# A change to a kernel

A Trainium2 kernel in Tile for eight cores. Each change is traced through the code before it is run; then its result is given, and at the end why.

## The inputs

From the reference program:

~~~python
D_MODEL = 1024
BATCH = 1
SEQ = 1024
DEPTH = 1
CHUNK = 64
N_META = 16
EPS = 1e-6
POOL_GROUPS = 4
POOL_WINDOWS = (2, 4, 8, 16)
POOL_WIDTH = D_MODEL // 4
POOL_GDIM = POOL_WIDTH // POOL_GROUPS
CONV_WIDTH = D_MODEL // 4
CONV_KSIZE = 31
FOX_HEADS = 8
FOX_HEAD_DIM = 64
FOX_WIDTH = FOX_HEADS * FOX_HEAD_DIM
Q_BLOCK = 128
N_BRANCH = 3
IN_SPLITS = (POOL_WIDTH, CONV_WIDTH, CONV_WIDTH, FOX_WIDTH, FOX_WIDTH, FOX_WIDTH, FOX_HEADS, N_BRANCH * D_MODEL)
N_IN = sum(IN_SPLITS)
N_GROUPS = 4
EXPERTS_PER_GROUP = 4
N_EXPERTS = N_GROUPS * EXPERTS_PER_GROUP
TOP_K = 2
EXPERT_HIDDEN = D_MODEL // 4
kernel_name = "hybrid_pool_conv_fox_hmoe_meta"
_drawn_inputs = setup_float32
def setup_float32(seed: int = 0) -> dict:
    key = jax.random.key(0)
    ks = jax.random.split(key, 32)
    f32 = jnp.float32
    nrm = lambda k, shape, s: (jax.random.normal(k, shape, f32) * s).astype(f32)
    D = D_MODEL
    return {
        "x": nrm(ks[0], (BATCH, SEQ, D), 1.0),
        "meta": nrm(ks[1], (N_META, D), 1.0),
        "norm1_g": 1.0 + nrm(ks[2], (DEPTH, D), 0.02),
        "w_in": nrm(ks[3], (DEPTH, D, N_IN), D ** -0.5),
        "b_forget": jax.random.uniform(ks[4], (DEPTH, FOX_HEADS), f32, 1.0, 6.0),
        "pool_w": nrm(ks[5], (DEPTH, POOL_GROUPS, POOL_GDIM, POOL_GDIM), POOL_GDIM ** -0.5),
        "pool_b": nrm(ks[6], (DEPTH, POOL_GROUPS, POOL_GDIM), 0.01),
        "pool_scale": 1.0 + nrm(ks[7], (DEPTH, POOL_WIDTH), 0.1),
        "conv_w": nrm(ks[8], (DEPTH, CONV_KSIZE, CONV_WIDTH), CONV_KSIZE ** -0.5),
        "conv_b": nrm(ks[9], (DEPTH, CONV_WIDTH), 0.01),
        "conv_ln_g": 1.0 + nrm(ks[10], (DEPTH, CONV_WIDTH), 0.02),
        "conv_ln_b": nrm(ks[11], (DEPTH, CONV_WIDTH), 0.01),
        "w_out_a": nrm(ks[12], (DEPTH, POOL_WIDTH, D), POOL_WIDTH ** -0.5),
        "w_out_b": nrm(ks[13], (DEPTH, CONV_WIDTH, D), CONV_WIDTH ** -0.5),
        "w_out_c": nrm(ks[14], (DEPTH, FOX_WIDTH, D), FOX_WIDTH ** -0.5),
        "w_o": nrm(ks[15], (DEPTH, D, D), D ** -0.5),
        "norm2_g": 1.0 + nrm(ks[16], (DEPTH, D), 0.02),
        "router_g": nrm(ks[17], (DEPTH, D, N_GROUPS), D ** -0.5),
        "router_g_b": nrm(ks[18], (DEPTH, N_GROUPS), 0.01),
        "router_e": nrm(ks[19], (DEPTH, D, N_EXPERTS), D ** -0.5),
        "router_e_b": nrm(ks[20], (DEPTH, N_EXPERTS), 0.01),
        "exp_w1": nrm(ks[21], (DEPTH, N_EXPERTS, D, EXPERT_HIDDEN), D ** -0.5),
        "exp_w3": nrm(ks[22], (DEPTH, N_EXPERTS, D, EXPERT_HIDDEN), D ** -0.5),
        "exp_w2": nrm(ks[23], (DEPTH, N_EXPERTS, EXPERT_HIDDEN, D), EXPERT_HIDDEN ** -0.5),
        "final_g": 1.0 + nrm(ks[24], (D,), 0.02),
    }
def setup_float32(seed=0):
    import zlib
    import numpy as np
    out = dict(_drawn_inputs(seed))
    spreads = {}
    factors = {'norm1_g': 2.754,
     'pool_b': 23.799,
     'conv_b': 5.543,
     'conv_ln_g': 16.46,
     'conv_ln_b': 32.451,
     'router_g_b': 20.557,
     'router_e_b': 43.311,
     'final_g': 8.083,
     'norm2_g': 6.217}
    for name, (base, spread) in spreads.items():
        noise = np.random.default_rng([zlib.crc32(name.encode()), seed]).standard_normal(out[name].shape)
        drawn = base * np.exp(spread * noise) if base else spread * noise
        out[name] = __import__('jax').numpy.asarray(drawn.astype(out[name].dtype))
    for name, factor in factors.items():
        out[name] = (out[name] * factor).astype(out[name].dtype)
    return out
def setup_inputs():
    return {k: jnp.asarray(v).astype(jnp.bfloat16) for k, v in setup_float32(0).items()}
~~~

## The kernel

This version passes the check below.

~~~python
import numpy as np
import concourse.bass as bass
import concourse.tile as tile
from concourse import mybir
F32 = mybir.dt.float32
BF = mybir.dt.bfloat16
HF = mybir.dt.float16
ALU = mybir.AluOpType
ACT = mybir.ActivationFunctionType
AX = mybir.AxisListType
GROUPS = [list(range(8))]
EPS = 1e-6
CAP = 64
LIM = CAP
NEG = -1e30
def input_shard_spec():
    return {}
def kernel(tc, ins, outs):
    nc = tc.nc
    out = outs[0]
    from contextlib import ExitStack
    with ExitStack() as es:
        P = es.enter_context(tc.sbuf_pool(name="sb", bufs=1))
        PR = es.enter_context(tc.sbuf_pool(name="rot", bufs=2))
        psA = es.enter_context(tc.psum_pool(name="psA", bufs=2))
        psB = es.enter_context(tc.psum_pool(name="psB", bufs=2))
        psC = es.enter_context(tc.psum_pool(name="psC", bufs=2))
        def T(shape, dt, name, tag=None):
            return P.tile(shape, dt, name=name, tag=tag or name)
        def A2(dt=F32):
            n = 1024 if dt == F32 else 2048
            return psA.tile([128, n], dt, name="pa", tag="pa")
        def B1(dt=F32):
            n = 512 if dt == F32 else 1024
            return psB.tile([128, n], dt, name="pb", tag="pb")
        def C1(dt=F32):
            n = 512 if dt == F32 else 1024
            return psC.tile([128, n], dt, name="pc", tag="pc")
        mm = nc.tensor.matmul
        V, S, G = nc.vector, nc.scalar, nc.gpsimd
        pid = nc.sync.partition_id()
        x = ins["x"]
        w_in = ins["w_in"]
        id_f = T([128, 128], F32, "id_f")
        id_b = T([128, 128], BF, "id_b")
        id_h = T([128, 128], HF, "id_h")
        tri = T([128, 128], F32, "tri")
        stri = T([128, 128], BF, "stri")
        cmask = T([128, 128], BF, "cmask")
        cmaskT = T([128, 128], BF, "cmaskT")
        ones_f = T([128, 128], F32, "ones_f")
        iota = T([128, CAP], F32, "iota")
        mhalf = T([128, 9], F32, "mhalf")
        V.memset(ones_f[:], 1.0)
        V.memset(cmask[:], 0.0)
        V.memset(cmaskT[:], 0.0)
        V.memset(mhalf[:], -0.5)
        ebase = T([128, 9], F32, "ebase")
        V.memset(ebase[:], float(np.e))
        lnw = T([128, 1], F32, "lnw")
        S.activation(lnw[:], ones_f[:, 0:1], ACT.Ln)
        G.affine_select(out=id_f[:], in_=ones_f[:], pattern=[[-1, 128]], compare_op=ALU.is_equal, fill=0.0, base=0, channel_multiplier=1)
        V.tensor_copy(id_b[:], id_f[:])
        V.tensor_copy(id_h[:], id_f[:])
        SYNC = mybir.DependencyInfo(mybir.DependencyClass.Sync, mybir.DependencyReason.DATA)
        chain = []
        def load(dst, src, depth=2):
            d = nc.sync.dma_start(out=dst, in_=src)
            if len(chain) >= depth:
                tc.add_manual_dep(d.ins, chain[-depth].ins.name, SYNC, reason="paced loads")
            chain.append(d)
            return d
        x_all = T([128, 8, 1024], BF, "x_all", "w_o")
        x_own = T([128, 1024], BF, "x_own")
        x_hal = T([32, 1024], BF, "x_hal")
        x_meta = T([16, 1024], BF, "x_meta")
        hm_src = T([32, 1024], BF, "hm_src")
        hmask = T([32, 2], F32, "hmask")
        stage1 = T([8, 128], BF, "stage1")
        stage = T([128, 128], BF, "stage")
        V.memset(hm_src[:], 0.0)
        m_np = np.zeros((8, 32, 2), np.float32)
        m_np[1:, :, 0] = 1.0
        m_np[0, :, 1] = 1.0
        m_dr = nc.inline_tensor(m_np, name="halo_mask_tab")
        wi = w_in[0].rearrange("(k p) n -> p k n", p=128)
        xv = x[0].rearrange("(s p) f -> p s f", p=128)
        w_own = T([128, 8, 194], BF, "w_own")
        bfo = T([128, 1], BF, "bfo")
        w_ab = T([128, 8, 768], BF, "w_ab")
        w_g = [T([128, 8, 1024], BF, "w_g%d" % i) for i in range(3)]
        S.dma_start(out=stage1[:], in_=ins["norm1_g"][0].rearrange("(c p) -> c p", p=128))
        S.dma_start(out=x_meta[:], in_=ins["meta"][:, :])
        for q in range(3):
            nc.sync.dma_start(out=w_own[:, :, q * 64:(q + 1) * 64], in_=wi[:, :, bass.ds(pid * 64 + 768 + q * 512, 64)])
        with nc.allow_non_contiguous_dma(reason="one forget column"):
            nc.sync.dma_start(out=w_own[:, :, 192:193], in_=wi[:, :, bass.ds(pid + 2304, 1)])
        for q in range(4):
            if q == 2:
                nc.sync.dma_start(out=x_own[:], in_=x[0, bass.ds(pid * 128, 128), :])
                nc.sync.dma_start(out=x_hal[:], in_=x[0, bass.ds((pid * 128 + 992) % 1024, 32), :])
                nc.sync.dma_start(out=hm_src[16:32, :], in_=ins["meta"][:, :])
                nc.sync.dma_start(out=hmask[:], in_=m_dr[bass.ds(pid, 1), :, :].rearrange("a p f -> (a p) f"))
            load(x_all[:, 2 * q:2 * q + 2, :], xv[:, 2 * q:2 * q + 2, :], 9)
        nc.sync.dma_start(out=bfo[:], in_=ins["b_forget"][0, bass.ds(pid, 1)].partition_broadcast(128))
        rb_g = T([128, 20], BF, "rb")
        g2bc = T([128, 1024], BF, "g2bc", "x_meta")
        w_r = T([128, 8, 20], BF, "w_r")
        pw = T([128, 2, 128], BF, "pw")
        V.memset(pw[:], 0.0)
        V.memset(stage[:], 0.0)
        for c in range(2):
            load(w_ab[:, :, c * 384:(c + 1) * 384], wi[:, :, c * 384:(c + 1) * 384])
        wos = T([128, 1024], BF, "wos")
        nc.sync.dma_start(out=wos[:], in_=ins["w_o"][0, bass.ds(pid * 128, 128), :])
        load(w_r[:, :, 0:4], ins["router_g"][0].rearrange("(k p) n -> p k n", p=128))
        load(w_r[:, :, 4:20], ins["router_e"][0].rearrange("(k p) n -> p k n", p=128))
        for g6 in range(6):
            load(w_g[g6 // 2][:, :, (g6 % 2) * 512:(g6 % 2 + 1) * 512], wi[:, :, 2312 + g6 * 512:2312 + (g6 + 1) * 512])
        w_oab = T([128, 2, 2, 1024], BF, "w_oab")
        w_oa, w_ob = w_oab[:, 0], w_oab[:, 1]
        w_oc = T([128, 4, 1024], BF, "w_oc")
        w_o = T([128, 8, 1024], BF, "w_o")
        load(w_oa, ins["w_out_a"][0].rearrange("(k p) n -> p k n", p=128))
        load(w_ob, ins["w_out_b"][0].rearrange("(k p) n -> p k n", p=128))
        load(w_oc[:], ins["w_out_c"][0].rearrange("(k p) n -> p k n", p=128))
        wov = ins["w_o"][0].rearrange("(k p) n -> p k n", p=128)
        load(w_o[:, 0:4], wov[:, 0:4])
        load(w_o[:, 4:8], wov[:, 4:8])
        load(g2bc[:], ins["norm2_g"][0].partition_broadcast(128))
        e13 = T([128, 2, 2, 8, 256], BF, "e13", "w_g0")
        e1, e3 = e13[:, 0], e13[:, 1]
        e2 = T([128, 2, 2, 1024], BF, "e2", "w_oab")
        for e in range(2):
            load(e1[:, e], ins["exp_w1"][0, bass.ds(pid + 8 * e, 1)].rearrange("a (k p) n -> p (a k) n", p=128))
            load(e3[:, e], ins["exp_w3"][0, bass.ds(pid + 8 * e, 1)].rearrange("a (k p) n -> p (a k) n", p=128))
        for e in range(2):
            load(e2[:, e], ins["exp_w2"][0, bass.ds(pid + 8 * e, 1)].rearrange("a (k p) n -> p (a k) n", p=128))
        fgbc = T([128, 1024], BF, "fgbc", "wos")
        load(fgbc[:], ins["final_g"][:].partition_broadcast(128))
        G.affine_select(out=tri[:], in_=ones_f[:], pattern=[[1, 128]], compare_op=ALU.is_ge, fill=0.0, base=0, channel_multiplier=-1)
        G.affine_select(out=cmask[:], in_=cmask[:], pattern=[[-1, 128]], compare_op=ALU.is_ge, fill=NEG, base=0, channel_multiplier=1)
        G.affine_select(out=cmaskT[:], in_=cmaskT[:], pattern=[[1, 128]], compare_op=ALU.is_ge, fill=NEG, base=0, channel_multiplier=-1)
        G.iota(iota[:], pattern=[[1, CAP]], base=1000, channel_multiplier=0, allow_small_or_imprecise_dtypes=True)
        V.tensor_tensor(out=stri[:], in0=tri[:], in1=id_f[:], op=ALU.subtract)
        pwarm = A2()
        for i in range(6):
            mm(pwarm[:, 0:128], id_f[:], id_f[:], start=True, stop=True, skip_group_check=True)
        def warm(n):
            for _ in range(n):
                mm(pwarm[:, 512:1024], id_b[:], id_b[:].unsqueeze(1).to_broadcast([128, 4, 128]), start=True, stop=True, skip_group_check=True)
        def rsqrt(dst, src, n, scale, w=1):
            t = P.tile([128, w], F32, name="rs_t%d" % rsqrt.k)
            rsqrt.k += 1
            V.tensor_scalar(out=t[0:n], in0=src, scalar1=scale, scalar2=EPS, op0=ALU.mult, op1=ALU.add)
            G.tensor_tensor(out=dst, in0=t[0:n], in1=mhalf[0:n, 0:w], op=ALU.pow)
        rsqrt.k = 0
        vecT = T([128, 128], F32, "vecT")
        pv = B1(BF)
        nc.tensor.transpose(pv[:, 0:8], stage1[:], id_b[0:8, 0:8])
        g1T = T([128, 8], F32, "g1T")
        V.tensor_copy(g1T[:], pv[:, 0:8])
        def vec(nme, i):
            if nme == "norm1_g":
                return g1T[:, i:i + 1]
            k = rows[nme] + i
            return vecT[:, k:k + 1]
        wq = T([128, 8, 194], HF, "wq")
        wl = T([128, 8, 128], HF, "wl")
        wt32 = T([128, 8, 193], F32, "wt32", "t1")
        g1b = g1T[:].unsqueeze(2)
        xT = T([128, 8, 1040], BF, "xT")
        junk = T([128, 1024], BF, "junk")
        junk2 = T([128, 1024], BF, "junk2")
        ss = T([128, 12], F32, "ss")
        V.memset(ss[:, 8:9], 1.0)
        rstd_a = T([128, 9], F32, "rstd_a")
        qT = T([97, 1024], HF, "qT")
        kT = T([97, 1040], HF, "kT")
        V.memset(qT[64:96, :], 8.0)
        V.memset(kT[64:96, :], 0.0)
        V.memset(kT[96:97, :], 8.0)
        vt = T([128, 9, 66], HF, "vt")
        V.memset(vt[:, :, 64:66], 1.0)
        rep = T([128, 1040], F32, "rep")
        z = T([128, 9], F32, "z")
        za = T([128, 9], F32, "za")
        zm = T([128, 9], F32, "zm")
        zt = T([128, 9, 2], F32, "zt")
        V.memset(zt[:], 0.0)
        lf = T([128, 9], F32, "lf")
        def xpose(s):
            px = C1(BF) if s % 2 else B1(BF)
            pxv = px[:].rearrange("p (k t) -> p k t", k=8)
            for k in range(8):
                nc.tensor.transpose(pxv[:, k, :], x_all[:, s, k * 128:(k + 1) * 128], id_b[:])
            V.tensor_copy(xT[:, :, s * 128:(s + 1) * 128], pxv)
        def square(s, e):
            if e is S:
                S.activation(junk[:], x_all[:, s, :], ACT.Square, accum_out=ss[:, s:s + 1])
            else:
                e.scalar_tensor_tensor(out=junk2[:], in0=x_all[:, s, :], scalar=1.0, in1=x_all[:, s, :], op0=ALU.mult, op1=ALU.mult,
                                       accum_out=ss[:, s:s + 1])
        pqks = {}
        reps = {}
        def qk_mm(h, c0, c1, i_):
            n = c1 - c0
            if i_ == 0:
                pqks[h] = A2()
            for k in range(8):
                mm(pqks[h][:, 0:n], (wq, wl)[i_][:, k, 0:128], xT[:, k, c0:c1], start=(i_ == 0 and k == 0), stop=(i_ == 1 and k == 7))
        def rep_mm(h, c0, c1):
            prep_ = C1()
            for s in range(c0 // 128, (c1 + 127) // 128):
                n = min(128, c1 - s * 128)
                mm(prep_[:, s * 128 - c0:s * 128 - c0 + n], rstd_a[0:n, s:s + 1].to_broadcast([n, 128]), id_f[0:n, 0:n], start=True, stop=True,
                   skip_group_check=True)
            S.copy(rep[:, c0:c1], prep_[:, 0:c1 - c0])
        def qk_out(h, c0, c1):
            n = c1 - c0
            V.tensor_tensor(out=kT[0:64, c0:c1], in0=pqks[h][64:128, 0:n], in1=rep[64:128, c0:c1], op=ALU.mult)
            if h < 2:
                V.tensor_tensor(out=qT[0:64, c0:c1], in0=pqks[h][0:64, 0:n], in1=rep[0:64, c0:c1], op=ALU.mult)
        pvs = {}
        def vproj(t0, t1_):
            pvs[t0] = B1()
            for s in range(t0, t1_):
                n = 128 if s < 8 else 16
                for k in range(8):
                    mm(pvs[t0][0:n, (s - t0) * 66:(s - t0) * 66 + 66], xT[:, k, s * 128:s * 128 + n], wq[:, k, 128:194], start=(k == 0), stop=(k == 7),
                       skip_group_check=True)
        def vout(t0, t1_):
            pv3 = pvs[t0][:, 0:330].rearrange("p (a b) -> p a b", a=5)
            parts = [(128, t0, min(t1_, 8))] + ([(16, 8, 9)] if t1_ == 9 else [])
            for n, a_, b_ in parts:
                rb_ = rstd_a[0:n, a_:b_].unsqueeze(2)
                V.tensor_tensor(out=zt[0:n, a_:b_, :], in0=pv3[0:n, a_ - t0:b_ - t0, 64:66], in1=rb_.to_broadcast([n, b_ - a_, 2]), op=ALU.mult)
            c = slice(t0, t1_)
            V.scalar_tensor_tensor(out=z[:, c], in0=zt[:, c, 0], scalar=bfo[:], in1=zt[:, c, 1], op0=ALU.add, op1=ALU.add)
            V.tensor_scalar(out=zm[:, c], in0=z[:, c], scalar1=0.0, scalar2=None, op0=ALU.min)
            V.scalar_tensor_tensor(out=za[:, c], in0=zm[:, c], scalar=2.0, in1=z[:, c], op0=ALU.mult, op1=ALU.subtract)
            vout.last = G.tensor_tensor(out=za[:, c], in0=ebase[:, c], in1=za[:, c], op=ALU.pow)
            S.activation(za[:, c], za[:, c], ACT.Ln, bias=1.0)
            for n, a_, b_ in parts:
                rb_ = rstd_a[0:n, a_:b_].unsqueeze(2)
                V.tensor_tensor(out=vt[0:n, a_:b_, 0:64], in0=pv3[0:n, a_ - t0:b_ - t0, 0:64], in1=rb_.to_broadcast([n, b_ - a_, 64]), op=ALU.mult)
            V.tensor_tensor(out=lf[:, c], in0=zm[:, c], in1=za[:, c], op=ALU.subtract)
        uh = T([128, 8, 160], HF, "uh")
        ul = T([128, 8, 160], HF, "ul")
        rstd = T([128, 1], F32, "rstd")
        rstd_h = T([32, 1], F32, "rstd_h")
        scn = T([128, 8], F32, "scn")
        F9 = T([128, 9], F32, "F9")
        F27 = T([128, 9, 2], HF, "F27")
        ET = mybir.EngineType
        tmp_h = T([128, 8, 160], F32, "tmp_h", "th")
        hal, hal2 = x_hal, hm_src
        xTo = T([128, 8, 128], BF, "xTo")
        with tc.manual_schedule(engines={ET.PE, ET.Activation, ET.DVE, ET.Pool}):
            V.tensor_tensor(out=wt32[:], in0=w_own[:, :, 0:193], in1=g1b.to_broadcast([128, 8, 193]), op=ALU.mult)
            S.copy(wq[:, :, 0:193], wt32[:])
            warm(10)
            xpose(0)
            xpose(1)
            square(0, S)
            square(1, S)
            V.tensor_tensor(out=wq[:, :, 193:194], in0=wt32[:, :, 192:193], in1=wq[:, :, 192:193], op=ALU.subtract)
            G.tensor_tensor(out=wl[:], in0=wt32[:, :, 0:128], in1=wq[:, :, 0:128], op=ALU.subtract)
            warm(2)
            xpose(2)
            xpose(3)
            square(2, S)
            square(3, V)
            pxo = C1(BF)
            for k in range(8):
                nc.tensor.transpose(pxo[:, k * 128:(k + 1) * 128], x_own[:, k * 128:(k + 1) * 128], id_b[:])
            V.tensor_tensor(out=tmp_h[:, :, 32:160], in0=pxo[:].rearrange("p (k t) -> p k t", k=8), in1=g1b.to_broadcast([128, 8, 128]), op=ALU.mult)
            V.tensor_copy(xTo[:], pxo[:].rearrange("p (k t) -> p k t", k=8))
            qk_mm(0, 0, 512, 0)
            rsqrt(rstd_a[:, 0:4], ss[:, 0:4], 128, 1.0 / 1024, 4)
            xpose(4)
            xpose(5)
            square(4, S)
            square(5, S)
            rep_mm(0, 0, 512)
            xpose(6)
            xpose(7)
            px2 = C1(BF)
            px2v = px2[:, 0:128].rearrange("p (k t) -> p k t", k=8)
            for k in range(8):
                nc.tensor.transpose(px2v[:, k, :], x_meta[:, k * 128:(k + 1) * 128], id_b[0:16, 0:16])
            V.tensor_copy(xT[:, :, 1024:1040], px2v)
            S.activation(junk[0:16], x_meta[:], ACT.Square, accum_out=ss[0:16, 8:9])
            square(6, V)
            square(7, S)
            rsqrt(rstd_a[:, 4:9], ss[:, 4:9], 128, 1.0 / 1024, 5)
            qk_mm(0, 0, 512, 1)
            vproj(0, 4)
            vproj(4, 9)
            qk_out(0, 0, 512)
            vout(0, 4)
            qk_mm(1, 512, 1024, 0)
            vout(4, 9)
            V.tensor_tensor_scan(out=scn[:], data0=ones_f[:, 0:8], data1=lf[:, 0:8], initial=0.0, op0=ALU.mult, op1=ALU.add)
            pF = B1()
            mm(pF[:, 0:9], tri[:], lf[:], start=True, stop=False, skip_group_check=True)
            mm(pF[:, 0:8], ones_f[0:16, :], lf[0:16, 8:9].to_broadcast([16, 8]), start=False, stop=False, skip_group_check=True)
            mm(pF[:, 1:8], ones_f[:], scn[:, 0:7], start=False, stop=True, skip_group_check=True)
            V.tensor_scalar(out=F9[:], in0=pF[:, 0:9], scalar1=-1.0, scalar2=60000.0, op0=ALU.mult, op1=ALU.min)
            V.tensor_copy(F27[:, :, 0], F9[:])
            V.tensor_tensor(out=F27[:, :, 1], in0=F9[:], in1=F27[:, :, 0], op=ALU.subtract)
            rep_mm(1, 512, 1024)
            rep_mm(2, 1024, 1040)
            S.activation(lnw[:], za[:, 8:9], ACT.Exp)
            S.activation(junk[:], x_own[:], ACT.Square, accum_out=ss[:, 9:10])
            V.tensor_scalar(out=hal2[:], in0=hm_src[:], scalar1=hmask[:, 1:2], scalar2=None, op0=ALU.mult)
            V.scalar_tensor_tensor(out=hal[:], in0=x_hal[:], scalar=hmask[:, 0:1], in1=hal2[:], op0=ALU.mult, op1=ALU.add)
            S.activation(junk[0:32], hal[:], ACT.Square, accum_out=ss[0:32, 10:11])
            qk_mm(1, 512, 1024, 1)
            qk_mm(2, 1024, 1040, 0)
            qk_mm(2, 1024, 1040, 1)
            pN = B1(HF)
            for s in range(8):
                nc.tensor.transpose(pN[0:2, s * 128:s * 128 + 128], F27[:, s, :], id_h[:])
            pN2 = B1(HF)
            nc.tensor.transpose(pN2[0:2, 0:16], F27[0:16, 8, :], id_h[0:16, 0:16])
            S.copy(kT[64:66, 0:512], pN[0:2, 0:512])
            V.tensor_copy(kT[64:66, 512:1024], pN[0:2, 512:1024])
            V.tensor_copy(kT[64:66, 1024:1040], pN2[0:2, 0:16])
            qk_out(1, 512, 1024)
            V.tensor_tensor(out=kT[0:64, 1024:1040], in0=pqks[2][64:128, 0:16], in1=rep[64:128, 1024:1040], op=ALU.mult)
            pxh = C1(BF)
            for k in range(8):
                nc.tensor.transpose(pxh[:, k * 32:(k + 1) * 32], hal[:, k * 128:(k + 1) * 128], id_b[0:32, 0:32])
        V.tensor_tensor(out=tmp_h[:, :, 0:32], in0=pxh[:, 0:256].rearrange("p (k t) -> p k t", k=8), in1=g1b.to_broadcast([128, 8, 32]), op=ALU.mult)
        rsqrt(rstd[:], ss[:, 9:10], 128, 1.0 / 1024)
        rsqrt(rstd_h[:], ss[0:32, 10:11], 32, 1.0 / 1024)
        pr_bc = C1()
        mm(pr_bc[:, 0:32], rstd_h[:].to_broadcast([32, 128]), id_f[0:32, 0:32], start=True, stop=True, skip_group_check=True)
        mm(pr_bc[:, 32:160], rstd[:].to_broadcast([128, 128]), id_f[:], start=True, stop=True, skip_group_check=True)
        V.tensor_tensor(out=tmp_h[:], in0=tmp_h[:], in1=pr_bc[:, 0:160].unsqueeze(1).to_broadcast([128, 8, 160]), op=ALU.mult)
        S.copy(uh[:], tmp_h[:])
        G.tensor_tensor(out=ul[:], in0=tmp_h[:], in1=uh[:], op=ALU.subtract)
        last_pow = vout.last
        rows = {}
        r = 0
        for nme, cnt in (("norm2_g", 8), ("pool_b", 2), ("pool_scale", 2),
                         ("conv_b", 2), ("conv_ln_g", 2), ("conv_ln_b", 2), ("conv_w", 62)):
            rows[nme] = r
            if nme == "pool_b":
                src = ins[nme][0].rearrange("a b -> (a b)").rearrange("(c p) -> c p", p=128)
            elif nme == "conv_w":
                src = ins[nme][0].rearrange("k (c p) -> (k c) p", p=128)
            else:
                src = ins[nme][0].rearrange("(c p) -> c p", p=128)
            d = G.dma_start(out=stage[r:r + cnt, :], in_=src)
            tc.add_manual_dep(d.ins, last_pow.ins.name, SYNC, reason="late small loads")
            r += cnt
        for g in range(4):
            c, h = g // 2, g % 2
            d = G.dma_start(out=pw[h * 64:h * 64 + 64, c, h * 64:h * 64 + 64], in_=ins["pool_w"][0, g])
            tc.add_manual_dep(d.ins, last_pow.ins.name, SYNC, reason="late small loads")
        G.dma_start(out=rb_g[:, 0:4], in_=ins["router_g_b"][0].partition_broadcast(128))
        G.dma_start(out=rb_g[:, 4:20], in_=ins["router_e_b"][0].partition_broadcast(128))
        oS = T([128, 8, 104], HF, "oS")
        pv2_ = C1(BF)
        nc.tensor.transpose(pv2_[:, 0:128], stage[:], id_b[:])
        V.tensor_copy(vecT[:], pv2_[:, 0:128])
        gw32 = T([128, 8, 20], F32, "gw32")
        gwr = T([128, 8, 40], HF, "gwr")
        V.tensor_tensor(out=gw32[:], in0=w_r[:], in1=vecT[:, 0:8].unsqueeze(2).to_broadcast([128, 8, 20]), op=ALU.mult)
        V.tensor_copy(gwr[:, :, 0:20], gw32[:])
        V.tensor_tensor(out=gwr[:, :, 20:40], in0=gw32[:], in1=gwr[:, :, 0:20], op=ALU.subtract)
        pwo = C1(BF)
        for k in range(8):
            nc.tensor.transpose(pwo[:, k * 128:(k + 1) * 128], wos[:, k * 128:(k + 1) * 128], id_b[:])
        wosT = T([128, 8, 128], BF, "wosT", "junk2")
        S.copy(wosT[:], pwo[:].rearrange("p (k t) -> p k t", k=8))
        plw = C1()
        for k in range(8):
            mm(plw[:, 0:40], wosT[:, k, :], gwr[:, k, :], start=(k == 0), stop=(k == 7), skip_group_check=True)
        for k in range(8):
            mm(plw[:, 40:80], xTo[:, k, :], gwr[:, k, :], start=(k == 0), stop=(k == 7), skip_group_check=True)
        lw = T([128, 80], F32, "lw")
        V.tensor_copy(lw[:], plw[:, 0:80])
        worf = T([128, 20], F32, "worf")
        worp = T([128, 40], HF, "worp")
        lgx = T([128, 20], F32, "lgx")
        V.tensor_tensor(out=worf[:], in0=lw[:, 0:20], in1=lw[:, 20:40], op=ALU.add)
        V.tensor_tensor(out=lgx[:], in0=lw[:, 40:60], in1=lw[:, 60:80], op=ALU.add)
        V.tensor_copy(worp[:, 0:20], worf[:])
        V.tensor_tensor(out=worp[:, 20:40], in0=worf[:], in1=worp[:, 0:20], op=ALU.subtract)
        G.tensor_copy(oS[:, :, 64:104], worp[:].unsqueeze(1).to_broadcast([128, 8, 40]))
        mxs = T([128, 8], F32, "mxs")
        mxm = T([128, 8], F32, "mxm")
        nm16 = T([128, 8], HF, "nm16")
        oR = T([128, 8, 104], HF, "oR")
        den = T([128, 8, 1], F32, "den")
        for half in (0, 1):
            i0 = half * 4
            pSm = B1()
            for i in range(i0, i0 + 4):
                mm(pSm[:, (i - i0) * 16:(i - i0) * 16 + 16], qT[0:96, i * 128:(i + 1) * 128], kT[0:96, 1024:1040], start=True, stop=True,
                   skip_group_check=True)
            V.reduce_max(mxm[:, i0:i0 + 4], pSm[:, 0:64].rearrange("p (a b) -> p a b", a=4), axis=AX.X)
            for i in range(i0, i0 + 4):
                W = 128 * (i + 1)
                pS = A2()
                for a in range(0, W, 512):
                    b = min(W, a + 512)
                    mm(pS[:, a:b], qT[0:96, i * 128:(i + 1) * 128], kT[0:96, a:b], start=True, stop=(b < W), skip_group_check=True)
                    if b == W:
                        mm(pS[:, W - 128:W], id_b[:], cmask[:], start=False, stop=True, skip_group_check=True)
                V.reduce_max(mxs[:, i:i + 1], pS[:, 0:W], axis=AX.X)
            V.tensor_tensor(out=mxs[:, i0:i0 + 4], in0=mxs[:, i0:i0 + 4], in1=mxm[:, i0:i0 + 4], op=ALU.max)
            V.tensor_scalar(out=nm16[:, i0:i0 + 4], in0=mxs[:, i0:i0 + 4], scalar1=-0.125, scalar2=None, op0=ALU.mult)
            pM = B1(HF)
            for i in range(4):
                nc.tensor.transpose(pM[0:1, i * 128:(i + 1) * 128], nm16[:, i0 + i:i0 + i + 1], id_h[:])
            V.tensor_copy(qT[96:97, i0 * 128:i0 * 128 + 512], pM[0:1, 0:512])
        for half in (0, 1):
            i0 = half * 4
            pos = {}
            for j0 in list(range(0, i0 + 4, 2)) + [8]:
                pST = A2()
                pe_ = T([128, 1024], HF, "pe%d_%d" % (j0, half), "pe%d" % j0)
                off = 0
                n = 128 if j0 < 8 else 16
                for j in ((j0, j0 + 1) if j0 < 8 else (8,)):
                    qa = max(i0, j) if j < 8 else i0
                    Q = (i0 + 4 - qa) * 128
                    mm(pST[0:n, off:off + Q], kT[:, j * 128:j * 128 + n], qT[:, qa * 128:(i0 + 4) * 128], start=True, stop=(j < i0 or j == 8),
                       skip_group_check=True)
                    if i0 <= j < 8:
                        mm(pST[:, off:off + 128], id_b[:], cmaskT[:], start=False, stop=True, skip_group_check=True)
                    pos[j] = (n, qa, pe_, off)
                    off += Q
                S.activation(pe_[0:n, 0:off], pST[0:n, 0:off], ACT.Exp, scale=0.125)
            po = B1()
            for i in range(i0, i0 + 4):
                lst = [8] + list(range(i + 1))
                for m_, j in enumerate(lst):
                    n, qa, pe_, off = pos[j]
                    c_ = off + (i - qa) * 128
                    mm(po[:, (i - i0) * 65:(i - i0) * 65 + 65], pe_[0:n, c_:c_ + 128], vt[0:n, j, 0:65],
                       start=(m_ == 0), stop=(m_ == len(lst) - 1), skip_group_check=True)
            pov = po[:, 0:260].rearrange("p (a b) -> p a b", a=4)
            V.reciprocal(den[:, i0:i0 + 4, :], pov[:, :, 64:65])
            V.tensor_tensor(out=oS[:, i0:i0 + 4, 0:64], in0=pov[:, :, 0:64], in1=den[:, i0:i0 + 4, :].to_broadcast([128, 4, 64]), op=ALU.mult)
        def exchange(dst, src, pat, kind, n=1):
            with tc.collective(replica_groups=GROUPS, shared_outs=[dst], sems=1) as cc:
                (recv,) = cc.sems
                inc = cc.remote_dma_broadcast_einops(dst, src, remote_sem=recv, **{kind: pat})
                cc.wait_inc(recv, inc, acquire=[dst])
        exchange(oR[:], oS[:], "R p S f -> S p R f", "rearrange")
        ab = T([128, 2, 160], F32, "ab")
        th = T([128, 2, 160], F32, "th2")
        glu = T([128, 2, 160], F32, "glu")
        def abproj(ch):
            pc = C1()
            for src_i, u in enumerate((uh, ul)):
                for k in range(8):
                    mm(pc[:, 0:160], w_ab[:, k, ch * 128:(ch + 1) * 128], u[:, k, :], start=(src_i == 0 and k == 0),
                       stop=(src_i == 1 and k == 7))
            return pc
        for c in (1, 0):
            pbg = abproj(4 + c)
            S.activation(th[:, c, :], pbg[:, 0:160], ACT.Tanh, scale=0.5)
            pbv = abproj(2 + c)
            V.scalar_tensor_tensor(out=glu[:, c, :], in0=th[:, c, :], scalar=1.0, in1=pbv[:, 0:160], op0=ALU.add, op1=ALU.mult)
        cacc = T([128, 2, 128], F32, "cacc")
        cac2 = T([128, 128], F32, "cac2")
        hv = T([128, 6], F32, "hv")
        for n_, (nme, f_) in enumerate((("conv_b", 2.0), ("conv_ln_g", 0.25), ("conv_ln_b", 0.5))):
            V.tensor_scalar(out=hv[:, 2 * n_:2 * n_ + 2], in0=vecT[:, rows[nme]:rows[nme] + 2], scalar1=f_, scalar2=None, op0=ALU.mult)
        diag = T([128, 31, 128], BF, "diag", "xT")
        cw1 = vecT[:, rows["conv_w"]:rows["conv_w"] + 62].rearrange("p (k c) -> p k c", c=2)[:, :, 1:2]
        for k0, k1 in ((0, 16), (16, 31)):
            G.tensor_tensor(out=diag[:, k0:k1, :], in0=id_b[:].unsqueeze(1).to_broadcast([128, k1 - k0, 128]),
                            in1=cw1[:, k0:k1].to_broadcast([128, k1 - k0, 128]), op=ALU.mult)
        gh = T([128, 160], HF, "gh")
        gl = T([128, 160], HF, "gl")
        S.copy(gh[:], glu[:, 1, :])
        V.tensor_tensor(out=gl[:], in0=glu[:, 1, :], in1=gh[:], op=ALU.subtract)
        pcv = B1()
        for k in range(31):
            mm(pcv[:, 0:128], diag[:, k, :], gh[:, 2 + k:130 + k], start=(k == 0), stop=False)
            mm(pcv[:, 0:128], diag[:, k, :], gl[:, 2 + k:130 + k], start=False, stop=(k == 30))
        S.activation(cacc[:, 1, :], pcv[:, 0:128], ACT.Identity, bias=hv[:, 1:2])
        V.tensor_scalar(out=cacc[:, 0, :], in0=glu[:, 0, 2:130], scalar1=vec("conv_w", 0), scalar2=hv[:, 0:1],
                        op0=ALU.mult, op1=ALU.add)
        V.tensor_scalar(out=cac2[:], in0=glu[:, 0, 3:131], scalar1=vec("conv_w", 2), scalar2=None, op0=ALU.mult)
        for k in range(2, 31):
            acc = cac2[:] if k % 2 else cacc[:, 0, :]
            V.scalar_tensor_tensor(out=acc, in0=glu[:, 0, 2 + k:130 + k], scalar=vec("conv_w", k * 2), in1=acc, op0=ALU.mult, op1=ALU.add)
        V.tensor_tensor(out=cacc[:, 0, :], in0=cacc[:, 0, :], in1=cac2[:], op=ALU.add)
        def split(name, src, shape, fast=False):
            h = T(shape, HF, name + "_h")
            l = T(shape, HF, name + "_l")
            if fast:
                S.copy(h[:], src)
                V.tensor_tensor(out=l[:], in0=src, in1=h[:], op=ALU.subtract)
            else:
                G.tensor_copy(h[:], src)
                G.tensor_tensor(out=l[:], in0=src, in1=h[:], op=ALU.subtract)
            return h, l
        csq = T([128, 2, 128], F32, "csq", "dif")
        S.activation(csq[:], cacc[:], ACT.Square)
        pst = B1()
        for i_, src in enumerate((cacc, csq)):
            for c in range(2):
                mm(pst[:, i_:i_ + 1], src[:, c, :], ones_f[:, 0:1], start=(c == 0), stop=(c == 1), skip_group_check=True)
        cst = T([128, 6], F32, "cst")
        V.tensor_scalar(out=cst[:, 0:2], in0=pst[:, 0:2], scalar1=1.0 / 256, scalar2=None, op0=ALU.mult)
        V.tensor_tensor(out=cst[:, 2:3], in0=cst[:, 0:1], in1=cst[:, 0:1], op=ALU.mult)
        V.tensor_tensor(out=cst[:, 2:3], in0=cst[:, 1:2], in1=cst[:, 2:3], op=ALU.subtract)
        rsqrt(cst[:, 3:4], cst[:, 2:3], 128, 0.25)
        V.scalar_tensor_tensor(out=cst[:, 4:5], in0=cst[:, 0:1], scalar=-1.0, in1=cst[:, 3:4], op0=ALU.mult, op1=ALU.mult)
        prep = B1()
        mm(prep[:, 0:128], cst[:, 3:4].to_broadcast([128, 128]), id_f[:], start=True, stop=True, skip_group_check=True)
        mm(prep[:, 128:256], cst[:, 4:5].to_broadcast([128, 128]), id_f[:], start=True, stop=True, skip_group_check=True)
        zc = T([128, 2, 128], F32, "zc", "glu")
        V.tensor_tensor(out=zc[:], in0=cacc[:], in1=prep[:, 0:128].unsqueeze(1).to_broadcast([128, 2, 128]), op=ALU.mult)
        V.tensor_tensor(out=zc[:], in0=zc[:], in1=prep[:, 128:256].unsqueeze(1).to_broadcast([128, 2, 128]), op=ALU.add)
        yc_ = T([128, 2, 128], F32, "ycv")
        tc_ = T([128, 2, 128], F32, "tcv")
        for c in range(2):
            V.tensor_scalar(out=yc_[:, c, :], in0=zc[:, c, :], scalar1=hv[:, 2 + c:3 + c], scalar2=hv[:, 4 + c:5 + c],
                            op0=ALU.mult, op1=ALU.add)
        S.activation(tc_[:], yc_[:], ACT.Tanh)
        V.scalar_tensor_tensor(out=yc_[:], in0=tc_[:], scalar=1.0, in1=yc_[:], op0=ALU.add, op1=ALU.mult)
        yh, yl = split("ycs", yc_[:], [128, 2, 128], True)
        for c in range(2):
            pa_ = abproj(c)
            S.copy(ab[:, c, :], pa_[:, 0:160])
        s2 = T([128, 2, 160], F32, "s2")
        s4 = T([128, 2, 160], F32, "s4")
        s8 = T([128, 160], F32, "s8")
        s16 = T([128, 160], F32, "s16")
        G.tensor_tensor(out=s2[:, :, 1:160], in0=ab[:, 0:2, 1:160], in1=ab[:, 0:2, 0:159], op=ALU.add)
        G.tensor_tensor(out=s4[:, :, 3:160], in0=s2[:, :, 3:160], in1=s2[:, :, 1:158], op=ALU.add)
        G.tensor_tensor(out=s8[:, 7:160], in0=s4[:, 1, 7:160], in1=s4[:, 1, 3:156], op=ALU.add)
        G.tensor_tensor(out=s16[:, 15:160], in0=s8[:, 15:160], in1=s8[:, 7:152], op=ALU.add)
        dif = T([128, 2, 128], F32, "dif")
        for pr0, c, st, wd in ((0, 0, s2[0:64, 0, 32:160], 2), (64, 0, s4[64:128, 0, 32:160], 4),
                               (0, 1, s8[0:64, 32:160], 8), (64, 1, s16[64:128, 32:160], 16)):
            V.scalar_tensor_tensor(out=dif[pr0:pr0 + 64, c, :], in0=st, scalar=1.0 / wd, in1=ab[pr0:pr0 + 64, c, 32:160],
                                   op0=ALU.mult, op1=ALU.subtract)
        dh, dl = split("dif", dif[:], [128, 2, 128])
        ypool = T([128, 2, 128], F32, "ypool")
        for c in range(2):
            pp = B1()
            mm(pp[:, 0:128], pw[:, c, :], dh[:, c, :], start=True, stop=False)
            mm(pp[:, 0:128], pw[:, c, :], dl[:, c, :], start=False, stop=True)
            V.tensor_scalar(out=ypool[:, c, :], in0=pp[:, 0:128], scalar1=vec("pool_b", c), scalar2=vec("pool_scale", c),
                            op0=ALU.add, op1=ALU.mult)
        yph, ypl = split("ypool", ypool[:], [128, 2, 128])
        gt = T([128, 3, 8, 128], F32, "gt", "w_ab")
        for b in (1, 0, 2):
            for hf in range(2):
                pg = C1()
                for ct in range(4):
                    ch = hf * 4 + ct
                    for k in range(8):
                        mm(pg[:, ct * 128:(ct + 1) * 128], w_g[b][:, k, ch * 128:(ch + 1) * 128], uh[:, k, 32:160], start=(k == 0), stop=(k == 7),
                           skip_group_check=True)
                S.activation(gt[:, b, hf * 4:hf * 4 + 4, :].rearrange("p a b -> p (a b)"), pg[:], ACT.Tanh, scale=0.5)
        t1 = T([128, 1024], F32, "t1")
        t2 = T([128, 1024], F32, "t2", "rep")
        def gated(b, dst, items):
            for hf in range(2):
                pa = C1()
                for ct in range(4):
                    ch = hf * 4 + ct
                    for n_, (w, u) in enumerate(items):
                        mm(pa[:, ct * 128:(ct + 1) * 128], w[:, ch * 128:(ch + 1) * 128], u, start=(n_ == 0), stop=(n_ == len(items) - 1),
                           skip_group_check=True)
                V.scalar_tensor_tensor(out=dst[:, hf * 512:(hf + 1) * 512], in0=gt[:, b, hf * 4:hf * 4 + 4, :].rearrange("p a b -> p (a b)"),
                                       scalar=1.0, in1=pa[:], op0=ALU.add, op1=ALU.mult)
        gated(0, t1, [(w_oa[:, c], u[:, c, :]) for c in range(2) for u in (yph, ypl)])
        gated(1, t2, [(w_ob[:, c], u[:, c, :]) for u in (yh, yl) for c in range(2)])
        for hf in range(2):
            sl = slice(hf * 512, (hf + 1) * 512)
            V.tensor_tensor(out=t1[:, sl], in0=t1[:, sl], in1=t2[:, sl], op=ALU.add)
        oT = T([128, 4, 128], HF, "oT")
        poT = B1(HF)
        for h in range(8):
            nc.tensor.transpose(poT[(h % 2) * 64:(h % 2) * 64 + 64, (h // 2) * 128:(h // 2) * 128 + 128], oR[:, h, 0:64], id_h[:])
        V.tensor_copy(oT[:].rearrange("p a b -> p (a b)"), poT[:, 0:512])
        mg = T([128, 1024], F32, "mg", "th")
        mh = T([128, 8, 128], HF, "mh", "qT")
        ml = T([128, 8, 128], HF, "ml", "kT")
        mhf, mlf = (t_[:].rearrange("p a b -> p (a b)") for t_ in (mh, ml))
        gated(2, mg, [(w_oc[:, j], oT[:, j, :]) for j in range(4)])
        for hf in range(2):
            sl = slice(hf * 512, (hf + 1) * 512)
            V.tensor_tensor(out=mhf[:, sl], in0=mg[:, sl], in1=t1[:, sl], op=ALU.add)
            G.tensor_tensor(out=mg[:, sl], in0=mg[:, sl], in1=t1[:, sl], op=ALU.add)
            G.tensor_tensor(out=mlf[:, sl], in0=mg[:, sl], in1=mhf[:, sl], op=ALU.subtract)
        pmx = A2()
        plg = B1()
        for h in range(2):
            sl = slice(h * 512, (h + 1) * 512)
            for k in range(8):
                mm(pmx[:, sl], mh[:, k, :], w_o[:, k, sl], start=(k == 0), stop=(k == 7), skip_group_check=True)
        for k in range(8):
            mm(plg[:, 0:40], mh[:, k, :], oR[:, k, 64:104], start=(k == 0), stop=False, skip_group_check=True)
        for k in range(8):
            mm(plg[:, 0:20], ml[:, k, :], oR[:, k, 64:84], start=False, stop=(k == 7), skip_group_check=True)
        h2 = T([128, 1024], F32, "h2")
        ss2 = T([128, 2], F32, "ss2")
        for h in range(2):
            sl = slice(h * 512, (h + 1) * 512)
            V.scalar_tensor_tensor(out=h2[:, sl], in0=pmx[:, sl], scalar=0.5, in1=x_own[:, sl], op0=ALU.mult, op1=ALU.add)
            S.activation(junk[:, sl], h2[:, sl], ACT.Square, accum_out=ss2[:, h:h + 1])
        V.tensor_tensor(out=ss[:, 11:12], in0=ss2[:, 0:1], in1=ss2[:, 1:2], op=ALU.add)
        rstd2 = T([128, 1], F32, "rstd2")
        rsqrt(rstd2[:], ss[:, 11:12], 128, 1.0 / 1024)
        lgr = T([128, 20], F32, "lgr")
        V.scalar_tensor_tensor(out=lgr[:], in0=plg[:, 20:40], scalar=0.5, in1=lgx[:], op0=ALU.mult, op1=ALU.add)
        V.scalar_tensor_tensor(out=lgr[:], in0=plg[:, 0:20], scalar=0.5, in1=lgr[:], op0=ALU.mult, op1=ALU.add)
        v_bf = T([128, 1024], BF, "v_bf", "hm_src")
        hg = T([128, 1024], F32, "hg", "t1")
        for h in range(2):
            sl = slice(h * 512, (h + 1) * 512)
            G.tensor_tensor(out=hg[:, sl], in0=h2[:, sl], in1=g2bc[:, sl], op=ALU.mult)
            S.activation(v_bf[:, sl], hg[:, sl], ACT.Copy, scale=rstd2[:])
        def keep_warm(src, n):
            pz = A2()
            for _ in range(n):
                mm(pz[:, 0:512], id_b[:], src, start=True, stop=True, skip_group_check=True)
        keep_warm(junk[:, 512:1024], 9)
        R = T([128, 128], F32, "rt")
        lg = R[:, 0:20]
        V.scalar_tensor_tensor(out=lg, in0=lgr[:], scalar=rstd2[:], in1=rb_g[:], op0=ALU.mult, op1=ALU.add)
        gm, ngm, gsum, gw, nm1, den2 = (R[:, 20 + i:21 + i] for i in range(6))
        oh, ge, a4, wj = (R[:, 32 + 4 * i:36 + 4 * i] for i in range(4))
        sel, comb, posm = (R[:, 64 + 16 * i:80 + 16 * i] for i in range(3))
        es8 = R[:, 48:56]
        top = R[:, 56:64]
        V.memset(es8, NEG)
        asb = T([128, 16], BF, "asb")
        V.reduce_max(gm, lg[:, 0:4], axis=AX.X)
        V.tensor_scalar(out=oh, in0=lg[:, 0:4], scalar1=gm, scalar2=None, op0=ALU.is_equal)
        ohb = oh.unsqueeze(2).to_broadcast([128, 4, 4])
        V.tensor_tensor(out=sel.rearrange("p (g j) -> p g j", g=4), in0=lg[:, 4:20].rearrange("p (g j) -> p g j", g=4), in1=ohb, op=ALU.mult)
        V.reduce_sum(es8[:, 0:4], sel.rearrange("p (g j) -> p j g", g=4), axis=AX.X)
        V.max(out=top, in_=es8)
        V.tensor_scalar(out=a4, in0=es8[:, 0:4], scalar1=top[:, 1:2], scalar2=None, op0=ALU.is_ge)
        V.tensor_tensor(out=asb[:].rearrange("p (g j) -> p g j", g=4), in0=ohb, in1=a4.unsqueeze(1).to_broadcast([128, 4, 4]), op=ALU.mult)
        ppos = B1()
        mm(ppos[:, 0:16], stri[:], asb[:], start=True, stop=True)
        V.scalar_tensor_tensor(out=posm, in0=asb[:], scalar=1000.0, in1=ppos[:, 0:16], op0=ALU.mult, op1=ALU.add)
        oneh = T([128, 16, CAP], BF, "oneh", "wl")
        for h in range(2):
            es_ = slice(h * 8, h * 8 + 8)
            V.tensor_tensor(out=oneh[:, es_, :], in0=iota[:].unsqueeze(1).to_broadcast([128, 8, CAP]),
                            in1=posm[:, es_].unsqueeze(2).to_broadcast([128, 8, CAP]), op=ALU.is_equal)
        V.tensor_scalar(out=ngm, in0=gm, scalar1=-1.0, scalar2=None, op0=ALU.mult)
        V.tensor_scalar(out=nm1, in0=top[:, 0:1], scalar1=-1.0, scalar2=None, op0=ALU.mult)
        S.activation(ge, lg[:, 0:4], ACT.Exp, bias=ngm, accum_out=gsum)
        S.activation(wj, es8[:, 0:4], ACT.Exp, bias=nm1)
        V.scalar_tensor_tensor(out=wj, in0=wj, scalar=1.0, in1=a4, op0=ALU.mult, op1=ALU.mult, accum_out=den2)
        V.tensor_tensor(out=gw, in0=den2, in1=gsum, op=ALU.mult)
        V.reciprocal(gw, gw)
        V.tensor_scalar(out=wj, in0=wj, scalar1=gw, scalar2=None, op0=ALU.mult)
        V.tensor_tensor(out=comb.rearrange("p (g j) -> p g j", g=4), in0=ohb, in1=wj.unsqueeze(1).to_broadcast([128, 4, 4]), op=ALU.mult)
        ohf = oneh[:].rearrange("p e s -> p (e s)")
        disp = T([128, 2, 8, 512], BF, "disp", "w_g1")
        mrv = T([128, 2, 8, 512], BF, "mrv", "w_g2")
        def exchange2(dst, src, pat):
            with tc.collective(replica_groups=GROUPS, shared_outs=[dst[0], dst[1]], sems=2) as cc:
                incs = [cc.remote_dma_broadcast_einops(dst[i], src[i], remote_sem=cc.sems[i], rearrange=pat) for i in range(2)]
                for i in range(2):
                    cc.wait_inc(cc.sems[i], incs[i], acquire=[dst[i]])
        n_ = 0
        for h in range(2):
            for k in range(8):
                pd = B1() if n_ % 2 else C1()
                mm(pd[:], v_bf[:, k * 128:(k + 1) * 128], ohf[:, h * 512:(h + 1) * 512], start=True, stop=True)
                o = disp[:, h, :, k * 64:(k + 1) * 64]
                i_ = pd[:].rearrange("p (a b) -> p a b", a=8)
                if n_ % 2:
                    S.copy(o, i_)
                else:
                    V.tensor_copy(o, i_)
                n_ += 1
        exchange2([mrv[:, 0], mrv[:, 1]], [disp[:, 0], disp[:, 1]], "R p S f -> S p R f")
        wt = T([128, 16, CAP], BF, "wt", "wq")
        G.tensor_tensor(out=wt[:], in0=oneh[:], in1=comb.unsqueeze(2).to_broadcast([128, 16, CAP]), op=ALU.mult)
        wtT = T([128, 8, 128], BF, "wtT")
        pw_ = B1(BF)
        for e in range(16):
            a, c = e // 8, e % 8
            nc.tensor.transpose(pw_[a * 64:a * 64 + 64, c * 128:(c + 1) * 128], wt[:, e, :], id_b[:])
        V.tensor_copy(wtT[:].rearrange("p a b -> p (a b)"), pw_[:])
        keep_warm(disp[:, 1, 7, :], 6)
        ones_b = T([128, 128], BF, "ones_b")
        V.memset(ones_b[:], 1.0)
        pcnt = B1()
        mm(pcnt[:, 0:16], ones_b[:], asb[:], start=True, stop=True)
        cnt = T([1, 17], mybir.dt.int32, "cnt")
        cntm = T([1, 1], F32, "cntm")
        V.tensor_copy(cnt[:, 0:16], pcnt[0:1, 0:16])
        V.reduce_max(cntm[:], pcnt[0:1, 0:16], axis=AX.X)
        V.tensor_copy(cnt[:, 16:17], cntm[:])
        n_max = nc.values_load(cnt[0:1, 16:17], min_val=0, max_val=128)
        with tc.If(n_max > LIM):
            over = T([128, 16], F32, "over")
            V.tensor_scalar(out=over[:], in0=posm, scalar1=1000.0 + LIM - 0.5, scalar2=None, op0=ALU.is_ge)
            V.tensor_tensor(out=over[:], in0=over[:], in1=comb, op=ALU.mult)
            vT = T([128, 8, 128], BF, "vT", "junk2")
            pvt = B1(BF)
            for k in range(8):
                nc.tensor.transpose(pvt[:, k * 128:(k + 1) * 128], v_bf[:, k * 128:(k + 1) * 128], id_b[:])
            V.tensor_copy(vT[:], pvt[:].rearrange("p (k t) -> p k t", k=8))
            f13 = T([128, 2, 8, 256], BF, "f13", "w_ab")
            f2 = T([128, 2, 1024], BF, "f2", "th")
            hT = T([128, 2, 128], BF, "hT", "dif")
            wcol = T([128, 1], F32, "wcol")
            with tc.For_i(0, 16) as e:
                n_e = nc.values_load(cnt[0:1, bass.ds(e, 1)], min_val=0, max_val=128)
                with tc.If(n_e > LIM):
                    for i, nme in enumerate(("exp_w1", "exp_w3")):
                        nc.sync.dma_start(out=f13[:, i], in_=ins[nme][0, bass.ds(e, 1)].rearrange("a (k p) n -> p (a k) n", p=128))
                    nc.sync.dma_start(out=f2[:], in_=ins["exp_w2"][0, bass.ds(e, 1)].rearrange("a (k p) n -> p (a k) n", p=128))
                    V.tensor_copy(wcol[:], over[:, bass.ds(e, 1)])
                    for m in range(2):
                        p1, p3 = B1(), C1()
                        for i, pp in enumerate((p1, p3)):
                            for k in range(8):
                                mm(pp[:, 0:128], f13[:, i, k, m * 128:(m + 1) * 128], vT[:, k, :], start=(k == 0), stop=(k == 7))
                        sl_ = PR.tile([128, 512], F32, name="silu_o", tag="silu")
                        S.activation(sl_[:, 0:128], p1[:, 0:128], ACT.Silu)
                        V.tensor_tensor(out=hT[:, m, :], in0=p3[:, 0:128], in1=sl_[:, 0:128], op=ALU.mult)
                    py_ = A2()
                    for h in range(2):
                        sl = slice(h * 512, (h + 1) * 512)
                        for m in range(2):
                            mm(py_[:, sl], hT[:, m, :], f2[:, m, sl], start=(m == 0), stop=(m == 1))
                    V.scalar_tensor_tensor(out=h2[:], in0=py_[:], scalar=wcol[:], in1=h2[:], op0=ALU.mult, op1=ALU.add)
        he = T([128, 2, 2, 512], BF, "he", "rep")
        for e in range(2):
            mrk = mrv[:, e].rearrange("p s (k c) -> p s k c", k=8)
            for m in range(2):
                p1, p3 = B1(), C1()
                for w, pp in ((e1, p1), (e3, p3)):
                    for k in range(8):
                        mm(pp[:], w[:, e, k, m * 128:(m + 1) * 128], mrk[:, :, k, :], start=(k == 0), stop=(k == 7))
                sl_ = PR.tile([128, 512], F32, name="silu", tag="silu")
                S.activation(sl_[:], p1[:], ACT.Silu)
                V.tensor_tensor(out=he[:, e, m, :], in0=p3[:], in1=sl_[:], op=ALU.mult)
        ysn = T([128, 2, 8, 512], BF, "ysn", "w_o")
        yrv = T([128, 2, 8, 512], BF, "yrv", "xT")
        for h in range(2):
            for s_ in range(8):
                py = B1() if s_ % 2 else C1()
                for m in range(2):
                    for e in range(2):
                        mm(py[e * 64:(e + 1) * 64, :], he[:, e, m, s_ * 64:(s_ + 1) * 64],
                           e2[:, e, m, h * 512:(h + 1) * 512], start=(m == 0), stop=(m == 1), skip_group_check=True)
                if s_ % 2:
                    S.copy(ysn[:, h, s_, :], py[:])
                else:
                    V.tensor_copy(ysn[:, h, s_, :], py[:])
        exchange2([yrv[:, 0], yrv[:, 1]], [ysn[:, 0], ysn[:, 1]], "R p S f -> S p R f")
        keep_warm(ysn[:, 1, 6, :], 6)
        pyo = A2()
        h3 = T([128, 1024], F32, "h3", "t1")
        ss3 = T([128, 3], F32, "ss3")
        for h in range(2):
            sl = slice(h * 512, (h + 1) * 512)
            for j in range(8):
                mm(pyo[:, sl], wtT[:, j, :], yrv[:, h, j, :], start=(j == 0), stop=(j == 7))
            V.tensor_tensor(out=h3[:, sl], in0=h2[:, sl], in1=pyo[:, sl], op=ALU.add)
            S.activation(junk[:, sl], h3[:, sl], ACT.Square, accum_out=ss3[:, h:h + 1])
        V.tensor_tensor(out=ss3[:, 2:3], in0=ss3[:, 0:1], in1=ss3[:, 1:2], op=ALU.add)
        rstd3 = T([128, 1], F32, "rstd3")
        rsqrt(rstd3[:], ss3[:, 2:3], 128, 1.0 / 1024)
        of = T([128, 1024], BF, "of", "x_hal")
        V.scalar_tensor_tensor(out=of[:], in0=h3[:], scalar=rstd3[:], in1=fgbc[:], op0=ALU.mult, op1=ALU.mult)
        oall = T([128, 8, 1024], BF, "oall", "w_g1")
        exchange(oall[:], of[:], "R p f -> S p R f", "repeat")
        nc.sync.dma_start(out=out[0].rearrange("(s p) f -> p s f", p=128), in_=oall[:])
~~~

## The check

Each version is built for the chip and then run in the instruction-level simulator with its race detector on. The run must end, and the outputs must be finite and agree with the reference within bounds. A version can fail by a data race, a semaphore race, a deadlock, NaN or inf, wrong values, a read of memory that it has not written, or a refusal by the build. The simulator fills memory that was never written with NaN and refuses most reads of bytes that still belong to an earlier tile. Tile gives a tile its slot at its first write; tiles of one tag take their slots in the order in which the code first writes them, while other ready work may be reordered; a deadlock over slots is found when the kernel is built. The race detector takes semaphore waits and drains, with what follows from them, as order. Queue order serves between TensorE's matmuls and transposes, except in the row-tile case below; on another engine it does not order a compute instruction's write after an earlier compute instruction's read, whatever the distance. It also counts as data races, when nothing orders them, two engines on one PSUM bank and 32-partition quadrant, reads included; two matmuls from different row tiles of one tiling mode into one bank and quadrant; and two Pool instructions in which different Q7 cores both read or both write the same 16 partitions, the cores being counted from each operand's start partition. A wait on an engine's compute instruction covers its earlier compute instructions. Most reads of SBUF or PSUM bytes last written under another tensor's name are refused, padding included.

## Change 1, to the kernel above

~~~diff
--- before.py
+++ after.py
@@ -2,6 +2,7 @@
 import concourse.bass as bass
 import concourse.tile as tile
 from concourse import mybir
+from concourse.libnrt import PhysicalAddress, get_dma_mask_from_physical, logical_to_physical_core_id
 F32 = mybir.dt.float32
 BF = mybir.dt.bfloat16
 HF = mybir.dt.float16
@@ -780,5 +781,16 @@
         of = T([128, 1024], BF, "of", "x_hal")
         V.scalar_tensor_tensor(out=of[:], in0=h3[:], scalar=rstd3[:], in1=fgbc[:], op0=ALU.mult, op1=ALU.mult)
         oall = T([128, 8, 1024], BF, "oall", "w_g1")
-        exchange(oall[:], of[:], "R p f -> S p R f", "repeat")
-        nc.sync.dma_start(out=out[0].rearrange("(s p) f -> p s f", p=128), in_=oall[:])
+        with tc.collective(replica_groups=GROUPS, shared_outs=[oall[:]], sems=1) as cc:
+            (recv,) = cc.sems
+            for arm in tc.SwitchCoreId([ET.Pool, ET.SP], n=128):
+                chip = arm.logical - arm.logical % 8
+                phys = [logical_to_physical_core_id(chip + r, arm.node_id_4) for r in range(8)]
+                root = PhysicalAddress.from_phys(phys[0], node_id=arm.node_id_4)
+                rank = arm.logical % 8
+                cc.remote_dma(oall[:, rank, :], of[:], remote_sem=recv, pid=root.pnc, routing_id=root.rid,
+                              dma_engine_mask=get_dma_mask_from_physical(phys[rank], phys[0]))
+                if rank == 0:
+                    n_arr = sum(bin(get_dma_mask_from_physical(p, phys[0])).count("1") for p in phys)
+                    cc.wait_inc(recv, n_arr, acquire=[oall[:]])
+                    nc.sync.dma_start(out=out[0].rearrange("(s p) f -> p s f", p=128), in_=oall[:])
~~~

### Trace

1. The diff, in order.
   - Import hunk: three names from `concourse.libnrt`. No buffer is touched.
   - Tail hunk, removed: `exchange(oall[:], of[:], "R p f -> S p R f", "repeat")`, with its one semaphore and its wait, and the output DMA that every core issued.
   - Tail hunk, added: a collective with one semaphore `recv`, a switch over 128 core ids on Pool and SP, one `remote_dma` per arm, and, for rank 0 only, a wait and the output DMA.
   - Buffers: `of` (tag `x_hal`), `oall` (tag `w_g1`) and DRAM `out`. No shape, tag, PSUM bank or pool changes.

2. Names. `ET` is assigned earlier by `ET = mybir.EngineType`, so `[ET.Pool, ET.SP]` resolves. `GROUPS`, `nc` and `out` exist. `pid=root.pnc` is a keyword and leaves the earlier variable `pid` alone. The bodies of the imported helpers are left out. Nothing printed contradicts their signatures, since both uses of the mask helper give a sending core and then `phys[0]`.

3. Arms by hand.
   - `arm.logical` = 0: `chip` = 0, `rank` = 0, root is `phys[0]`, and the destination is `oall[:, 0, :]`.
   - `arm.logical` = 3: `chip` = 0, `rank` = 3, and the destination is `oall[:, 3, :]` on the same root.
   - `arm.logical` = 7: `rank` = 7, destination `oall[:, 7, :]`.
   - `arm.logical` = 127: `chip` = 120, `rank` = 7, and the root is the first core of that chip.
   Eight cores of one chip therefore fill eight different slabs.

4. Shapes and data. `oall[:, rank, :]` is 128 by 1024 in BF, and so is `of[:]`. Each partition row is 2048 bytes at an offset of 2048·rank, with the last slab ending at 16384 bytes, the full row of `oall`. Slab r holds tokens 128r to 128r+127, since each core's `x_own` is `x[0, bass.ds(pid * 128, 128), :]`. The output view `"(s p) f -> p s f"` puts slab s at those rows. The layout on the root is therefore right.

5. Is `of` complete before it is sent? It is written by `V.scalar_tensor_tensor(out=of[:], ...)` and read by the transfer as its source argument. Tile follows that read-after-write through its access history. No new write of `of` follows, so nothing can overwrite it during the transfer. This closes.

6. Can a sender reach the root's `oall` while `disp` still owns the slot? `oall` shares tag `w_g1` with `disp`, whose last read on each core is `keep_warm(disp[:, 1, 7, :], 6)` or the dispatch exchange. The remote write is declared through `shared_outs=[oall[:]]`, the same declaration that the removed `exchange` made through `shared_outs=[dst]`. The collective's readiness protocol is not printed. What is visible is that the destination is still declared to it. No fault is shown here.

7. Semaphore count. Senders 0 to 7 each post on `recv` at the root. The wait is for `n_arr`, the popcount of the eight masks added up, and each mask is computed with the same pair as its sender's: `get_dma_mask_from_physical(phys[rank], phys[0])` against `get_dma_mask_from_physical(p, phys[0])`. With m engines per mask, the sum is 8m for equal masks, and it also follows unequal ones. The Trainium skill, in "DMA: Bandwidth & Descriptors", says each participating engine's last descriptor is a strongly ordered +1, landing after that engine's data. It describes a local copy, where the issuer tops the count up to 16. Whether a masked remote DMA tops up is left out. Read as one increment per masked engine, the wait is for the whole sum, so no partial arrival meets it.

8. Does the root's output DMA wait for the data? `cc.wait_inc(recv, n_arr, acquire=[oall[:]])` precedes `nc.sync.dma_start(... in_=oall[:])` and acquires all of `oall`. The DMA belongs to SP, one of the switch's engines. Its order after the arrivals follows from the acquire, not from queue position. This closes.

9. Do ranks 1 to 7 hang? They issue their send and have no `wait_inc`. Only the root's semaphore is raised by the printed transfers, and no sender waits on `recv`. The printed lines show no cycle.

10. What do ranks 1 to 7 leave in `out`? Before the change, each core received all eight slabs and ran the final `dma_start`. Now that line stands under `if rank == 0:`. For rank 3 the arm contains only `remote_dma` from `of` into the root's `oall`. A search for other writes of `out` finds only `out = outs[0]` and this DMA.

11. Could the root's write fill the other cores' `out`? The destination is plain `out[0]`, with no core address. In the kernel before the change, all eight cores wrote the whole `out` with nothing ordering those writes between cores, and it passed a race detector. That points to one output tensor per core. So on seven cores `out` is never written: 1024 by 1024 values each, which the simulator's fill makes NaN. Whether the comparison takes every core's output or only core 0's is not printed. The check says the outputs must be finite.

12. Legality of the rest. `remote_dma` moves SBUF to SBUF with no PSUM operand and no cast (BF to BF). Space is unchanged, as `of` and `oall` keep their sizes and tags.

13. Weighing. Slab indices, shapes, the wait total and the acquire on the root hold together. Lesser uncertainties are the increment per remote transfer and what the unseen helpers accept. First in rank is the unwritten `out` on ranks 1 to 7, which holds on every schedule. If all cores' outputs are compared, NaN is met there. If only core 0's is taken, the version passes. The forecast is NaN in an output, with substantial weight left on a pass.

Verdict before the run: it produces NaN or inf (chance of passing: 42 in 100).

### Result

The version passed the check.

## Why change 1 passed

A near version read memory that it had not written, or went out of bounds:

~~~text
concourse.bass_interp.WorkerFailure: Worker process crashed during simulation: 2 (exit code 1), 3 (exit code 1), 4 (exit code 1), 5 (exit code 1), 7 (exit code 1), 8 (exit code 1)
Worker 2 raised RuntimeError: Attempt to read data for sbuf tensor oall_1968 (id: 167) accessed memory that's potentially conflicting with
- disp_1537 (line 30, id: 140)
(The other workers' errors are in this exception's `raised`, and on stderr.)
~~~

From that version to this one:

~~~diff
--- before.py
+++ after.py
@@ -784,5 +784,5 @@
         with tc.collective(replica_groups=GROUPS, shared_outs=[oall[:]], sems=1) as cc:
             (recv,) = cc.sems
-            for arm in tc.SwitchCoreId([ET.Pool], n=128):
+            for arm in tc.SwitchCoreId([ET.Pool, ET.SP], n=128):
                 chip = arm.logical - arm.logical % 8
                 phys = [logical_to_physical_core_id(chip + r, arm.node_id_4) for r in range(8)]
@@ -794,3 +794,3 @@
                     n_arr = sum(bin(get_dma_mask_from_physical(p, phys[0])).count("1") for p in phys)
                     cc.wait_inc(recv, n_arr, acquire=[oall[:]])
-        nc.sync.dma_start(out=out[0].rearrange("(s p) f -> p s f", p=128), in_=oall[:])
+                    nc.sync.dma_start(out=out[0].rearrange("(s p) f -> p s f", p=128), in_=oall[:])
~~~

On ranks 1 to 7 nothing writes that core's `oall`: every arm sends `of` to `phys[0]`, so only the root's copy is filled. The risky place is therefore the read of `oall` by the output DMA.

The near version issued that DMA after the switch, on every core. Six workers (2, 3, 4, 5, 7 and 8) crashed, and the one message printed, worker 2's, says that reading `oall` touched bytes of `disp`, the earlier tenant of tag `w_g1`.

This version puts `nc.sync.dma_start(... in_=oall[:])` under `if rank == 0:` and adds `ET.SP` to the switch, so that SP takes part in the arms where the DMA stands. The read then runs only where all eight slabs arrive.

There `cc.wait_inc(recv, n_arr, acquire=[oall[:]])` executes nothing by itself. It makes this core's later accesses of `oall` wait for that arm's count, and the DMA is such a read. `n_arr` adds up the same masks that the senders use. The join pads the other arms up to it, so ranks 1 to 7 owe no arrival that never comes.

Seven cores still issue no write of `out`. The pass shows that the check did not fail on this; likely it takes core 0's output. Rules: the message for the read, the collective's own rules for the wait.

On a chip. No chip run of this version is shown, and a pass in the simulator leaves that open.

The trace in hindsight. Steps 10 and 11 read the code rightly: ranks 1 to 7 never write `out`. Step 13 went wrong. It turned "Whether the comparison takes every core's output or only core 0's is not printed" into a forecast of NaN. No printed line showed those seven outputs being compared, while the root's data path had closed in steps 4, 5 and 8, and step 7 had found a matching total, with only the increment per transfer left open.

Step 11's inference of one tensor per core is also weak support: whichever way `out` is held, `if rank == 0:` gives core 0 a complete result.

No step asked what a core other than the root holds in `oall`. That question, with `phys[0]` as the only destination, shows why the DMA has to stand inside the arm.

Step 9's finding holds, but its reason that "no sender waits on `recv`" is false: a Tile kernel waits at its end for every announced count, on ranks 1 to 7 too, and there the join's padding meets it. Step 7's count is consistent with the run, which ended without a hang or a reported race. No second fault was named.

To carry over. When a broadcast to all cores becomes a gather to one root, check that every read of the gathered buffer runs only on the root and after the acquire. Treat an output left unwritten on the other cores as a failure only where the check is known to read it.
